# A change to a kernel

A Trainium2 kernel in Tile for eight cores. Each change is traced through the code before it is run; then its result is given, and at the end why.

## The inputs

From the reference program:

~~~python
D_MODEL = 1024
BATCH = 1
SEQ = 512
DEPTH = 1
D_MIX = 2 * D_MODEL
SSD_WIDTH = D_MIX // 2
SSD_HEAD_DIM = 64
SSD_HEADS = SSD_WIDTH // SSD_HEAD_DIM
SSD_GROUPS = 2
SSD_HPG = SSD_HEADS // SSD_GROUPS
SSD_STATE = 128
SSD_CONV = 5
SSD_CHUNK = 64
XBC_WIDTH = SSD_WIDTH + 2 * SSD_GROUPS * SSD_STATE
HG_WIDTH = D_MIX - SSD_WIDTH
HG_EXPAND = 128
HG_HEADS = HG_WIDTH // HG_EXPAND
HG_DK = HG_EXPAND
HG_DV = HG_WIDTH // HG_HEADS
HG_CHUNK = 32
D_FF = 4 * D_MODEL
N_MOD = 6
EPS = 1e-6
LB_FLOOR = 1e-30
IN_SIZES = (SSD_WIDTH, XBC_WIDTH, SSD_HEADS, HG_WIDTH, HG_WIDTH, HG_WIDTH, HG_WIDTH, HG_WIDTH)
D_IN_PROJ = sum(IN_SIZES)
IN_SPLITS = tuple(np.cumsum(IN_SIZES)[:-1].tolist())
kernel_name = "hybrid_ssd_hgrn2_adaln_encoder"
_first_inputs = setup_float32
_narrow_inputs = setup_float32
~~~

The reference program's inputs, by name, type and shape, before any split over the cores:

~~~text
x: bfloat16 [1, 512, 1024]
c: bfloat16 [1, 1024]
ada_w: bfloat16 [1, 1024, 6144]
ada_b: bfloat16 [1, 6144]
norm_mix_w: bfloat16 [1, 1024]
norm_mlp_w: bfloat16 [1, 1024]
w_in: bfloat16 [1, 1024, 7696]
conv_w: bfloat16 [1, 5, 1536]
conv_b: bfloat16 [1, 1536]
dt_bias: bfloat16 [1, 2, 16]
a_log: bfloat16 [1, 2, 16]
d_skip: bfloat16 [1, 16]
ssd_norm_w: bfloat16 [1, 1024]
hg_lower_bounds: bfloat16 [2, 1, 1024]
hg_norm_w: bfloat16 [1, 128]
w_out: bfloat16 [1, 2048, 1024]
w_up: bfloat16 [1, 1024, 4096]
w_down: bfloat16 [1, 4096, 1024]
final_norm_w: bfloat16 [1024]
~~~

## The kernel

This version passes the check below.

~~~python
import numpy as np
import ml_dtypes
import concourse.bass as bass
from concourse import mybir
from concourse.kernels.custom_comms.mesh import (
    tile_mesh_einops_device,
)
BF = mybir.dt.bfloat16
F16 = mybir.dt.float16
F32 = mybir.dt.float32
AF = mybir.ActivationFunctionType
ALU = mybir.AluOpType
AX = mybir.AxisListType
G8 = [list(range(8))]
EPS = 1e-6
FLOOR = 1e-30
LEVELS = [("d", 0), ("f", 1), ("b", 1), ("f", 2), ("b", 2), ("f", 4), ("b", 4), ("f", 8), ("b", 8), ("f", 16), ("b", 16)]
MASKS = [("d", 0), ("f", 1), ("f", 2), ("f", 4), ("b", 1), ("b", 2), ("b", 4), ("b", 8), ("f", 8), ("f", 16), ("b", 16)]
NL = len(LEVELS)
KORD = (0, 2, 1, 3, 4, 7, 5, 6)
LNEXP = "natural_log_exp_and_others"
def input_shard_spec():
    core = ("core_a", "core_b", "hbm")
    return {
        "c": (None, core),
        "ada_w": (None, core, None),
        "dt_bias": (None, None, core),
        "a_log": (None, None, core),
        "d_skip": (None, core),
        "w_up": (None, None, core),
        "w_down": (None, core, None),
    }
def _const_masks():
    s = np.arange(32)[:, None]
    t = np.arange(32)[None, :]
    out = np.zeros((128, NL * 32 + 5 * 128), np.float32)
    for l, (d, h) in enumerate(MASKS):
        if d == "d":
            m = s == t
        else:
            a, b = (s, t) if d == "f" else (t, s)
            m = (a // (2 * h) == b // (2 * h)) & ((a // h) % 2 == 0) & ((b // h) % 2 == 1)
        out[:, l * 32:(l + 1) * 32] = np.tile(m.astype(np.float32), (4, 1))
    o = NL * 32
    out[:, o:o + 128] = np.eye(128, dtype=np.float32)
    u = np.arange(128)[:, None]
    v = np.arange(128)[None, :]
    out[:, o + 128:o + 256] = u <= v
    out[:, o + 256:o + 384] = u >= v
    b, r = u // 64, u % 64
    out[:, o + 384:o + 512] = v == b * 64 + (r % 16) * 4 + r // 16
    out[:, o + 512:o + 640] = v == (u % 32) * 4 + u // 32
    return out.astype(ml_dtypes.bfloat16)
def _const_tri():
    u = np.arange(128)[:, None]
    v = np.arange(128)[None, :]
    return np.concatenate([u <= v, u >= v, u > v, u < v, u >= 0 * v], axis=1).astype(np.float16)
def _const_f32():
    k = np.arange(128)[:, None]
    m = np.arange(128)[None, :]
    return ((k // 4 == m // 4) / 1024.0).astype(np.float32)
def kernel(tc, ins, outs):
    _body(tc, ins, outs)
def _body(tc, ins, outs):
    nc = tc.nc
    x = ins["x"][0]
    ada = ins["ada_w"][0]
    w_in = ins["w_in"][0]
    out = outs[0][0]
    V, S, T, P, Y = nc.vector, nc.scalar, nc.tensor, nc.gpsimd, nc.sync
    cm = nc.inline_tensor(_const_masks(), name="cmasks")
    ct = nc.inline_tensor(_const_tri(), name="ctri")
    cf = nc.inline_tensor(_const_f32(), name="cf32")
    with tc.sbuf_pool(name="sb", bufs=1) as sb, \
         tc.psum_pool(name="ps", bufs=4) as ps, \
         tc.psum_pool(name="psh", bufs=4) as psh, \
         tc.tile_pool(name="dr", bufs=1, space=bass.MemoryType.DRAM) as dr:
        def bank(name, dt=F32, n=512):
            return ps.tile([128, n], dt, name=name, tag="ps")
        def hbank(name):
            return psh.tile([128, 512], F32, name=name, tag="psh")
        S.preload_act_table_set(LNEXP)
        c_sb = sb.tile([128, 1], BF, name="c_sb")
        Y.dma_start(out=c_sb[:], in_=ins["c"][:, :].rearrange("o p -> p o"))
        ada_sb = [sb.tile([128, 2048], BF, name="ada1", tag="t4a"), sb.tile([128, 4096], BF, name="ada2")]
        S.dma_start(out=ada_sb[0][:], in_=ada[:, 0:2048])
        x_sb = sb.tile([128, 4, 1024], BF, name="x_sb", tag="x8")
        xv = x.rearrange("(tb p) d -> p tb d", p=128)
        for tb in range(4):
            (Y if tb % 2 == 0 else S).dma_start(out=x_sb[:, tb, :], in_=xv[:, tb, :])
        o = NL * 32
        cst = sb.tile([128, o + 640], BF, name="cst")
        idt = sb.tile([128, 128], BF, name="idt")
        P.dma_start(out=idt[:], in_=cm[:, o:o + 128])
        J2 = sb.tile([128, 128], F32, name="J2")
        permR = cst[:, o + 512:o + 640]
        permB = cst[:, o + 384:o + 512]
        tri = sb.tile([128, 5, 128], F16, name="tri")
        ident = idt[:]
        mdir = (cst[:, o + 128:o + 256], cst[:, o + 256:o + 384])
        mask = cst[:, 0:o].rearrange("p (l t) -> p l t", t=32)
        T_le, T_ge, L_gt, L_lt, ones16 = (tri[:, i, :] for i in range(5))
        PA, PB = 56, 35
        prmA = sb.tile([PA, 128], BF, name="prmA")
        prmB = sb.tile([PB, 128], BF, name="prmB")
        def rows(name):
            return ins[name][0].rearrange("(r p) -> r p", p=128)
        dtb = sb.tile([128, 4], BF, name="dtb")
        alg = sb.tile([128, 4], BF, name="alg")
        dsk = sb.tile([128, 1], BF, name="dsk")
        P.dma_start(out=dtb[:], in_=ins["dt_bias"][0].rearrange("d h -> (d h)").partition_broadcast(128))
        P.dma_start(out=alg[:], in_=ins["a_log"][0].rearrange("d h -> (d h)").partition_broadcast(128))
        for h in range(2):
            P.dma_start(out=dsk[64 * h:64 * h + 64, :], in_=ins["d_skip"][:, h:h + 1].broadcast_to([64, 1]))
        Y.dma_start(out=prmA[0:48, :], in_=rows("ada_b"))
        Y.dma_start(out=prmA[48:56, :], in_=rows("norm_mix_w"))
        P.dma_start(out=prmB[0:8, :], in_=rows("norm_mlp_w"))
        P.dma_start(out=prmB[8:16, :], in_=rows("ssd_norm_w"))
        P.dma_start(out=prmB[16:17, :], in_=ins["hg_norm_w"][:, :])
        pid = Y.partition_id()
        grp = pid // 4
        wv = w_in.rearrange("(k p) c -> p k c", p=128)
        cols = {"q": pid * 128 + 2576, "ff": pid * 128 + 3600, "fb": pid * 128 + 4624, "i": pid * 128 + 5648,
                "g": pid * 128 + 6672, "z": pid * 128, "x": pid * 128 + 1024, "B": grp * 128 + 2048, "C": grp * 128 + 2304}
        W = {}
        def load_w(n):
            if n != "ff":
                W[n] = sb.tile([128, 8, 128], BF, name="w_" + n)
            Y.dma_start(out=W[n][:], in_=wv[:, :, bass.ds(cols[n], 128)])
        ET = mybir.EngineType
        onesb = sb.tile([128, 128], BF, name="onesb")
        epsb = sb.tile([128, 1], F32, name="epsb")
        on1k = sb.tile([128, 128], BF, name="on1k")
        zed = sb.tile([128, 512], BF, name="zed")
        xps = {}
        def rstd(dst, src, sl=slice(0, 128)):
            S.activation(dst, src, AF.Ln, bias=epsb[sl])
            S.activation(dst, dst, AF.Exp, scale=-0.5)
        PT = sb.tile([128, PA + PB], F32, name="PT")
        def params(nm, src, n0, n1):
            pt_ps = bank("pt_" + nm, BF, 128)
            T.transpose(pt_ps[:, 0:n1 - n0], src[:], ident[0:n1 - n0, 0:n1 - n0])
            if n0:
                S.activation(PT[:, n0:n1], pt_ps[:, 0:n1 - n0], AF.Copy)
            else:
                V.tensor_copy(PT[:, n0:n1], pt_ps[:, 0:n1 - n0])
        cs = sb.tile([128, 1], BF, name="cs")
        def mods(part, b0, b1):
            n = b1 - b0
            mp = bank("mp%d" % part)
            for b in range(b0, b1):
                T.matmul(mp[:, b - b0:b - b0 + 1], ada_sb[part][:, (b - b0) * 128:(b - b0 + 1) * 128], cs[:], start=True, stop=True)
            ml = sb.tile([128, n], F32, name="ml%d" % part)
            if part:
                S.activation(ml[:], mp[:, 0:n], AF.Copy)
                return ml
            V.tensor_copy(ml[:], mp[:, 0:n])
            mg = sb.tile([128, 8, n], F32, name="mg%d" % part)
            tile_mesh_einops_device(tc, mg[:], ml[:], repeat="R p f -> S p R f", replica_groups=G8)
            return mg
        def mods_sum(part, mg, n):
            ms = sb.tile([128, n], F32, name="ms%d" % part)
            V.tensor_reduce(ms[:], mg[:].rearrange("p r c -> p c r"), AX.X, ALU.add)
            return ms
        hT = sb.tile([128, 8, 512], BF, name="hT", tag="t8b")
        with tc.manual_schedule(engines={ET.PE, ET.Activation, ET.DVE, ET.SP}):
            V.memset(zed[:], 0.0)
            V.memset(onesb[:], 1.0 / 128)
            V.memset(epsb[:], EPS)
            V.memset(on1k[:], 1.0 / 1024)
            for nm in ("B", "C", "x"):
                xps[nm] = sb.tile([128, 516], BF, name="xp_" + nm)
                V.memset(xps[nm][:, 0:2], 0.0)
                V.memset(xps[nm][:, 514:516], 0.0)
            def spin(n, dst=None):
                dst = hbank("warm") if dst is None else dst
                for _ in range(n):
                    T.matmul(dst[:], zed[:, 0:128], zed[:], start=True, stop=True)
            ce = sb.tile([128, 1], F32, name="ce")
            S.activation(ce[:], c_sb[:], AF.Exp, scale=-1.0)
            V.tensor_scalar(ce[:], ce[:], 1.0, None, ALU.add)
            V.reciprocal(ce[:], ce[:])
            V.tensor_mul(cs[:], ce[:], c_sb[:])
            spin(8)
            ss = sb.tile([128, 4], F32, name="ss")
            rx = sb.tile([128, 4], F32, name="rx")
            junk = sb.tile([128, 2, 1024], BF, name="junk", tag="t4b")
            xn = sb.tile([128, 4, 1024], BF, name="xn", tag="t8c")
            tps = [ps.tile([128, 2, 512], BF, name="tp%d" % k2, tag="ps") for k2 in range(3)] + [psh.tile([128, 2, 512], BF, name="tp3", tag="psh")]
            def stats(tb):
                if tb % 2:
                    S.activation(junk[:, 1, :], x_sb[:, tb, :], AF.Square, scale=1.0 / 32, accum_out=ss[:, tb:tb + 1])
                else:
                    return V.scalar_tensor_tensor(junk[:, 0, :], x_sb[:, tb, :], 1.0 / 1024, x_sb[:, tb, :], ALU.mult, ALU.mult, accum_out=ss[:, tb:tb + 1])
            def rstat(tb):
                rstd(rx[:, tb:tb + 2], ss[:, tb:tb + 2])
            def xnorm(tb):
                V.tensor_scalar(xn[:, tb, :], x_sb[:, tb, :], rx[:, tb:tb + 1], None, ALU.mult)
            def xpose(tb):
                for k in range(8):
                    T.transpose(tps[k // 2][:, k % 2, tb * 128:(tb + 1) * 128], xn[:, tb, k * 128:(k + 1) * 128], ident)
            mg1 = mods(0, 0, 16)
            stats(0)
            W["ff"] = sb.tile([128, 8, 128], BF, name="w_ff")
            V.tensor_copy(W["ff"][:, 0, 0:1], ss[:, 0:1])
            stats(1)
            stats(2)
            spin(7)
            rstat(0)
            stats(3)
            rstat(2)
            xnorm(0)
            xpose(0)
            xnorm(1)
            params("a", prmA, 0, PA)
            S.preload_act_table_set("sigmoid_and_others")
            xpose(1)
            xnorm(2)
            xpose(2)
            xnorm(3)
            ms1 = mods_sum(0, mg1, 16)
            mod1 = sb.tile([128, 16], F32, name="mod1")
            V.tensor_add(mod1[:], ms1[:], PT[:, 0:16])
            a1 = sb.tile([128, 8], F32, name="a1")
            V.scalar_tensor_tensor(a1[:], mod1[:, 8:16], 1.0, PT[:, 48:56], ALU.add, ALU.mult)
            xpose(3)
            cw, cb = ins["conv_w"][0], ins["conv_b"][:, :]
            Y.dma_start(out=prmB[17:18, :], in_=cb[:, bass.ds(pid * 128, 128)])
            Y.dma_start(out=prmB[20:25, :], in_=cw[:, bass.ds(pid * 128, 128)])
            Y.dma_start(out=prmB[18:20, :], in_=cb[0, 1024:1536].rearrange("(n g p) -> n g p", n=2, g=2)[:, bass.ds(grp, 1), :].rearrange("n g p -> (n g) p"))
            for n in range(2):
                Y.dma_start(out=prmB[25 + 5 * n:30 + 5 * n, :], in_=cw[:, bass.ds(grp * 128 + 1024 + 256 * n, 128)])
            load_w("ff")
            wdt = sb.tile([128, 8, 2], BF, name="wdt")
            Y.dma_start(out=wdt[:], in_=wv[:, :, bass.ds(pid * 2 + 2560, 2)])
            load_w("fb")
            load_w("q")
            Y.dma_start(out=tri[:].rearrange("p a b -> p (a b)"), in_=ct[:, :])
            Y.dma_start(out=cst[:], in_=cm[:, :])
            Y.dma_start(out=J2[:], in_=cf[:, :])
            for n in ("B", "C", "i", "x", "z", "g"):
                load_w(n)
            Y.dma_start(out=ada_sb[1][:], in_=ada[:, 2048:6144])
            wo = sb.tile([128, 16, 1024], BF, name="wo")
            wov = ins["w_out"][0].rearrange("(k p) d -> p k d", p=128)
            for q4 in range(4):
                Y.dma_start(out=wo[:, 4 * q4:4 * q4 + 4, :], in_=wov[:, 4 * q4:4 * q4 + 4, :])
            wu = sb.tile([128, 8, 512], BF, name="wu", tag="x8")
            Y.dma_start(out=wu[:], in_=ins["w_up"][0].rearrange("(k p) f -> p k f", p=128))
            wd = sb.tile([128, 4, 1024], BF, name="wd")
            Y.dma_start(out=wd[:], in_=ins["w_down"][0].rearrange("(k p) d -> p k d", p=128))
            xo = sb.tile([64, 1024], BF, name="xo")
            fnw = sb.tile([128, 256], BF, name="fnw")
            Y.dma_start(out=xo[:], in_=x[bass.ds(pid * 64, 64), :])
            fw = ins["final_norm_w"][:]
            Y.dma_start(out=fnw[:], in_=bass.AP(fw.tensor, fw.offset, [[0, 32], [256, 4], [1, 256]]))
            for k in KORD:
                src = tps[k // 2][:, k % 2, :]
                if k in (2, 3, 7):
                    S.activation(hT[:, k, :], src, AF.Identity, scale=a1[:, k:k + 1], bias=mod1[:, k:k + 1])
                else:
                    V.tensor_scalar(hT[:, k, :], src, a1[:, k:k + 1], mod1[:, k:k + 1], ALU.mult, ALU.add)
        region = tc.manual_schedule(engines={ET.PE, ET.Activation, ET.Pool})
        region.__enter__()
        class Exchange:
            def __init__(self, outs_, sems=None):
                self.ctx = tc.collective(replica_groups=G8, shared_outs=[t[:] for t in outs_], sems=sems or len(outs_))
                self.cc = self.ctx.__enter__()
                self.n = 0
            def send(self, dst, src, acq=None, **kw):
                sem = self.cc.sems[self.n]
                self.n += 1
                inc = self.cc.remote_dma_broadcast_einops(dst, src, remote_sem=sem, **kw)
                self.cc.wait_inc(sem, inc, acquire=[dst if acq is None else acq])
            def close(self):
                self.ctx.__exit__(None, None, None)
        def proj(name):
            p = bank("p_" + name)
            for k in KORD:
                T.matmul(p[:], W[name][:, k, :], hT[:, k, :], start=(k == KORD[0]), stop=(k == KORD[-1]))
                yield
            return p
        def run(g):
            while True:
                try:
                    next(g)
                except StopIteration as e:
                    return e.value
        F, QK = {}, {}
        qT = sb.tile([128, 512], BF, name="qT")
        SL = {"f": (0, 1), "b": (1, 0)}
        for d, n in (("f", "ff"), ("b", "fb")):
            p = run(proj(n))
            F[d, 1] = sb.tile([128, 512], F32, name="f_" + d)
            QK[d] = sb.tile([128, 2, 512], BF, name="qk_" + d)
            S.activation(F[d, 1][:], p[:], AF.Sigmoid)
            S.activation(QK[d][:, SL[d][1], :], p[:], AF.Sigmoid, scale=-1.0)
            V.tensor_scalar(F[d, 1][:], F[d, 1][:], FLOOR, None, ALU.add)
            for h in (1, 2, 4, 8, 16, 32, 64):
                nb = 512 // (2 * h)
                Fr = F[d, h][:].rearrange("p (b r) -> p r b", r=2)
                F[d, 2 * h] = sb.tile([128, nb], F32, name="F_%s%d" % (d, 2 * h))
                V.tensor_mul(F[d, 2 * h][:], Fr[:, 0, :], Fr[:, 1, :])
        dgs = [sb.tile([128, 5, 128], BF, name="dg%d" % ci) for ci in range(3)]
        def diag(ci, on_act):
            for j in range(5):
                sc_ = PT[:, 76 + 5 * ci + j:77 + 5 * ci + j]
                if on_act:
                    S.activation(dgs[ci][:, j, :], ident, AF.Copy, scale=sc_)
                else:
                    P.tensor_scalar(dgs[ci][:, j, :], ident, sc_, 1.0, ALU.mult, ALU.mult)
        p = run(proj("q"))
        S.activation(qT[:], p[:], AF.Copy)
        params("b", prmB, PA, PA + PB)
        K0 = sb.tile([128, 512], BF, name="K0")
        V.tensor_add(K0[:], QK["f"][:, 1, :], QK["b"][:, 0, :])
        V.tensor_mul(QK["b"][:, 1, :], F["b", 1][:], qT[:])
        V.tensor_mul(QK["f"][:, 0, :], F["f", 1][:], qT[:])
        diag(1, True)
        A = {}
        woff = {(0, 1): 0, (0, 2): 6, (0, 3): 10, (1, 1): 12, (1, 2): 18, (1, 3): 22}
        xbc, gate = {}, {}
        def w_dt():
            pdt = bank("p_dt")
            for c in range(4):
                for k in range(8):
                    T.matmul(pdt[:, 2 * c:2 * c + 2], hT[:, k, c * 128:(c + 1) * 128], wdt[:, k, :],
                             start=(c == 0 and k == 0), stop=(k == 7), skip_group_check=True)
                yield
            an = sb.tile([128, 4], F32, name="an")
            S.preload_act_table_set(LNEXP)
            S.activation(an[:], alg[:], AF.Exp)
            zr = sb.tile([128, 4, 4], F32, name="zr")
            zc = sb.tile([128, 16], F32, name="zc")
            dtt = A["dtt"] = sb.tile([128, 4, 4], F32, name="dtt")
            for d in range(2):
                V.tensor_add(zr[:, 2 * d:2 * d + 2, :], pdt[:, 0:8].rearrange("p (c h) -> p h c", h=2),
                             dtb[:, 2 * d:2 * d + 2].unsqueeze(2).broadcast_to([128, 2, 4]))
            zrf = zr[:].rearrange("p r c -> p (r c)")
            V.tensor_scalar(zc[:], zrf, 40.0, None, ALU.min)
            S.activation(zc[:], zc[:], AF.Exp)
            S.activation(zc[:], zc[:], AF.Ln, bias=1.0)
            V.tensor_max(dtt[:].rearrange("p r c -> p (r c)"), zrf, zc[:])
            la = A["la"] = sb.tile([128, 4, 4], F32, name="la")
            V.tensor_mul(la[:], dtt[:], an[:].unsqueeze(2).broadcast_to([128, 4, 4]))
            la16 = A["la16"] = sb.tile([128, 4, 4], F16, name="la16")
            V.tensor_scalar(la[:], la[:], -1.0, -60000.0, ALU.mult, ALU.max)
            V.tensor_copy(la16[:], la[:])
        def w_decay():
            la, la16 = A["la"], A["la16"]
            Rm = sb.tile([128, 4, 4, 128], F16, name="Rm", tag="t4c")
            Dd = A["Dd"] = sb.tile([128, 4, 512], BF, name="Dd", tag="t4d")
            for r in range(4):
                for c in range(4):
                    V.tensor_scalar(Rm[:, r, c, :], T_le if r < 2 else T_ge, la[:, r, c:c + 1], None, ALU.mult)
            for r in range(4):
                sg = bank("sg%d" % r)
                T.matmul(sg[:], L_gt if r < 2 else L_lt, Rm[:, r, :, :].rearrange("p c t -> p (c t)"), start=True, stop=True)
                S.activation(Dd[:, r, :], sg[:], AF.Exp)
                yield
            ee = A["ee"] = sb.tile([128, 2, 512], F32, name="ee", tag="t4f")
            for d in range(2):
                ep = bank("ep%d" % d)
                for c in range(4):
                    for h in range(2):
                        T.matmul(ep[64 * h:64 * h + 64, c * 128:(c + 1) * 128], la16[:, 2 * d + h, c:c + 1].broadcast_to([128, 64]),
                                 (T_le, T_ge)[d], start=True, stop=True)
                S.activation(ee[:, d, :], ep[:], AF.Exp)
                yield
            wp = bank("wp")
            first = True
            for d in range(2):
                for dl in (1, 2, 3):
                    n = 4 - dl
                    o_ = wp[:, woff[d, dl]:woff[d, dl] + 2 * n].rearrange("p (h c) -> p h c", h=2)
                    s0 = 0 if d == 0 else dl
                    lr = la16[:, 2 * d:2 * d + 2, :]
                    T.matmul(o_, (L_gt, L_lt)[d], lr[:, :, s0:s0 + n], start=first, stop=(dl == 1), skip_group_check=True)
                    first = False
                    for m in range(1, dl):
                        b0 = s0 + m if d == 0 else s0 - m
                        T.matmul(o_, ones16, lr[:, :, b0:b0 + n], start=False, stop=(m == dl - 1), skip_group_check=True)
            wx = A["wx"] = sb.tile([128, 24], F32, name="wx")
            S.activation(wx[:], wp[:, 0:24], AF.Exp)
            yield
        def w_proj_x(nm):
            p = yield from proj(nm)
            S.activation(xps[nm][:, 2:514], p[:], AF.Copy)
            if nm != "x":
                diag({"B": 2, "C": 0}[nm], True)
        def w_conv(nm):
            ci = {"x": 0, "B": 1, "C": 2}[nm]
            pc = bank("pc_" + nm)
            for j in range(5):
                T.matmul(pc[:], dgs[ci][:, j, :], xps[nm][:, j:j + 512], start=(j == 0), stop=(j == 4))
                yield
            xbc[nm] = sb.tile([128, 512], BF, name="c_" + nm)
            S.activation(xbc[nm][:], pc[:], AF.Silu, bias=PT[:, 73 + ci:74 + ci])
        vt = sb.tile([128, 4, 128], BF, name="vt")
        def w_v():
            vps = bank("vps")
            for c in range(4):
                for k in range(8):
                    T.matmul(vps[:, c * 128:(c + 1) * 128], hT[:, k, c * 128:(c + 1) * 128], W["i"][:, k, :], start=(k == 0), stop=(k == 7))
                    if k % 4 == 3:
                        yield
            S.activation(vt[:].rearrange("p a b -> p (a b)"), vps[:], AF.Copy)
        def w_scale(ks, on_act):
            for r in ks:
                if on_act:
                    S.activation(wo[:, r, :], wo[:, r, :], AF.Copy, scale=PT[:, 64 + r:65 + r])
                    yield
                else:
                    P.tensor_scalar(wo[:, r, :], wo[:, r, :], PT[:, 64 + r:65 + r], 1.0, ALU.mult, ALU.mult)
        def w_gate(nm):
            p = yield from proj(nm)
            gate[nm] = sb.tile([128, 512], BF, name="gate_" + nm)
            S.activation(gate[nm][:], p[:], AF.Silu)
        def w_mods2():
            ml = mods(1, 16, 48)
            A["mg2"] = sb.tile([128, 8, 32], F32, name="mg2")
            A["rs8"] = sb.tile([128, 8, 64], BF, name="rs8")
            A["rh8"] = sb.tile([128, 8, 64], BF, name="rh8")
            A["cc"] = Exchange([A["mg2"], A["rs8"], A["rh8"]])
            A["cc"].send(A["mg2"][:], ml[:], repeat="R p f -> S p R f")
            yield
        def w_scores():
            sc = A["sc"] = sb.tile([128, 4, 512], BF, name="sc", tag="t4b")
            scd = sb.tile([128, 2, 4, 128], BF, name="scd")
            for j in range(4):
                p = bank("sc%d" % j)
                T.matmul(p[:], xbc["B"][:, j * 128:(j + 1) * 128], xbc["C"][:], start=True, stop=True)
                S.activation(sc[:, j, :], p[:], AF.Copy)
                for d in range(2):
                    V.tensor_mul(scd[:, d, j, :], sc[:, j, j * 128:(j + 1) * 128], mdir[d])
                yield
            Dm = A["Dm"] = sb.tile([128, 4, 4, 128], BF, name="Dm", tag="t4e")
            for r in range(4):
                V.tensor_mul(Dm[:, r, :, :], A["Dd"][:, r, :].rearrange("p (c t) -> p c t", t=128), scd[:, r // 2, :, :])
        def w_xt():
            xtp = bank("xtp", BF)
            for j in range(4):
                T.transpose(xtp[:, j * 128:(j + 1) * 128], xbc["x"][:, j * 128:(j + 1) * 128], ident)
            xt = sb.tile([128, 4, 2, 64], BF, name="xt")
            S.activation(xt[:].rearrange("p c h v -> p (c h v)"), xtp[:], AF.Copy)
            xd = A["xd"] = sb.tile([128, 2, 4, 2, 64], BF, name="xd")
            for d in range(2):
                V.tensor_mul(xd[:, d], xt[:], A["dtt"][:, 2 * d:2 * d + 2, :].rearrange("p h c -> p c h").unsqueeze(3).broadcast_to([128, 4, 2, 64]))
            A["xg"] = {}
            for d in range(2):
                for dl in (1, 2, 3):
                    n = 4 - dl
                    s0 = 0 if d == 0 else dl
                    xg = A["xg"][d, dl] = sb.tile([128, n, 2, 64], BF, name="xg%d%d" % (d, dl))
                    wv_ = A["wx"][:, woff[d, dl]:woff[d, dl] + 2 * n].rearrange("p (h c) -> p c h", h=2)
                    (V, P)[d].tensor_mul(xg[:], xd[:, d, s0:s0 + n], wv_.unsqueeze(3).broadcast_to([128, n, 2, 64]))
            yield
        def w_off(d):
            yo = bank("yo%d" % d)
            first = True
            for dl in (1, 2, 3):
                n = 4 - dl
                s0 = 0 if d == 0 else dl
                for i in range(n):
                    sblk = s0 + i
                    tb = sblk + dl if d == 0 else sblk - dl
                    T.matmul(yo[:, tb * 128:(tb + 1) * 128], A["xg"][d, dl][:, i].rearrange("p h v -> p (h v)"), A["sc"][:, sblk, tb * 128:(tb + 1) * 128],
                             start=first, stop=(dl == 3), skip_group_check=True)
                    first = False
            cs_ = slice(128, 512) if d == 0 else slice(0, 384)
            u = A["u", d] = sb.tile([128, 384], BF, name="u%d" % d)
            A["last"] = V.tensor_mul(u[:], yo[:, cs_], A["ee"][:, d, cs_])
            yield
        def w_ssd():
            ys = bank("ys")
            T.matmul(ys[:], ddsk[:], xbc["x"][:], start=True, stop=False, skip_group_check=True)
            for d in range(2):
                for c in range(4):
                    for h in range(2):
                        T.matmul(ys[64 * h:64 * h + 64, c * 128:(c + 1) * 128], A["xd"][:, d, c, h, :], A["Dm"][:, 2 * d + h, c, :],
                                 start=False, stop=False, skip_group_check=True)
                yield
            for d in range(2):
                T.matmul(ys[:, slice(128, 512) if d == 0 else slice(0, 384)], ident, A["u", d][:], start=False, stop=(d == 1), skip_group_check=True)
            A["ys"] = ys
            yield
        def filler():
            yield from w_dt()
            yield from w_proj_x("B")
            yield from w_proj_x("C")
            yield from w_proj_x("x")
            yield from w_decay()
            yield from w_conv("B")
            yield from w_conv("C")
            yield from w_conv("x")
            yield from w_scores()
            yield from w_xt()
            yield from w_mods2()
            yield from w_gate("z")
            yield from w_v()
            yield from w_scale((6,), True)
            yield from w_gate("g")
            S.preload_act_table_set(LNEXP)
            yield from w_off(0)
            yield from w_off(1)
            for r in (5, 7):
                V.tensor_scalar(wo[:, r, :], wo[:, r, :], PT[:, 64 + r:65 + r], None, ALU.mult)
        fil = filler()
        def fill(n):
            for _ in range(n):
                if next(fil, "end") == "end":
                    return
        qv = {"f": QK["f"][:, 0, :], "b": QK["b"][:, 1, :], "d": qT[:]}
        kv = {"f": QK["f"][:, 1, :], "b": QK["b"][:, 0, :], "d": K0[:]}
        msk = sb.tile([128, 12, 4, 32], BF, name="msk")
        def update(d, h):
            eng = V if d == "f" or h >= 64 else P
            nb = 512 // (2 * h)
            full = QK[d][:]
            t = bass.AP(full.tensor, full.offset + h, [full.ap[0], [512 - h, 2], [2 * h, nb], [1, h]])
            Fr = F[d, h][:].rearrange("p (b r) -> p r b", r=2)
            eng.tensor_mul(t, t, Fr.unsqueeze(3).broadcast_to([128, 2, nb, h]))
        smf, smb, smx = hbank("smf"), hbank("smb"), hbank("smx")
        where = {("d", 0): (smf, 0), ("f", 1): (smf, 1), ("f", 2): (smf, 2), ("f", 4): (smf, 3),
                 ("b", 1): (smb, 0), ("b", 2): (smb, 1), ("b", 4): (smb, 2), ("b", 8): (smb, 3),
                 ("f", 8): (smx, 0), ("f", 16): (smx, 1), ("b", 16): (smx, 2)}
        def small(d, h):
            bk, l = where[d, h]
            for c in range(4):
                for g in range(4):
                    oo = c * 128 + 32 * g
                    T.matmul(bk[32 * g:32 * g + 32, l * 128 + c * 32:l * 128 + c * 32 + 32], kv[d][:, oo:oo + 32], qv[d][:, oo:oo + 32], start=True, stop=True)
        def apply_mask(bk, li, n):
            V.tensor_mul(msk[:, li:li + n, :, :], bk[:, 0:n * 128].rearrange("p (l c t) -> p l c t", l=n, t=32),
                         mask[:, li:li + n, :].unsqueeze(2).broadcast_to([128, n, 4, 32]))
        def mid(d, h):
            for b in range(512 // (2 * h)):
                lo, hi = 2 * h * b, 2 * h * b + h
                s0, t0 = (lo, hi) if d == "f" else (hi, lo)
                cix = s0 // 128
                T.matmul(at_d[s0 % 128:s0 % 128 + h, cix * 128 + t0 % 128:cix * 128 + t0 % 128 + h],
                         kv[d][:, s0:s0 + h], qv[d][:, t0:t0 + h], start=True, stop=True)
        ddsk = sb.tile([128, 128], BF, name="ddsk")
        dskf = sb.tile([128, 1], F32, name="dskf")
        fill(8)
        for h in (1, 2, 4, 8, 16):
            small("b", h)
            update("b", h)
            small("f", h)
            update("f", h)
            if h == 1:
                small("d", 0)
            if h == 4:
                apply_mask(smf, 0, 4)
            if h == 16:
                apply_mask(smb, 4, 4)
                apply_mask(smx, 8, 3)
            fill(6)
            if h == 4:
                P.tensor_copy(dskf[:], dsk[:])
                P.tensor_scalar(ddsk[:], ident, dskf[:], 1.0, ALU.mult, ALU.mult)
        at_d = hbank("at_d")
        for h in (32, 64):
            for d in ("b", "f"):
                mid(d, h)
                update(d, h)
            fill(6)
        run(w_scale((0, 1, 2, 3, 4), False))
        cps = hbank("cps")
        for l in range(NL):
            T.matmul(cps[:, 0:128], ident, msk[:, l, :, :].rearrange("p c t -> p (c t)"), start=(l == 0), stop=(l == NL - 1))
        at1 = hbank("at1")
        for i, (d, sblk, tblk) in enumerate((("b", 1, 0), ("b", 3, 2), ("f", 0, 1), ("f", 2, 3))):
            T.matmul(at1[:, i * 128:(i + 1) * 128], kv[d][:, sblk * 128:sblk * 128 + 128], qv[d][:, tblk * 128:tblk * 128 + 128], start=True, stop=True)
        update("b", 128)
        update("f", 128)
        cmp_ = sb.tile([128, 128], BF, name="cmp_")
        V.tensor_copy(cmp_[:], cps[:, 0:128])
        a1s = sb.tile([128, 4, 128], BF, name="a1s")
        S.activation(a1s[:].rearrange("p a b -> p (a b)"), at1[:], AF.Copy)
        region.__exit__(None, None, None)
        region = tc.manual_schedule(engines={ET.PE, ET.Activation, ET.Pool, ET.DVE})
        region.__enter__()
        fill(6)
        atv = at_d[:].rearrange("p (c t) -> p c t", t=128)
        for g in range(4):
            T.matmul(atv[32 * g:32 * g + 32, :, 32 * g:32 * g + 32], ident[:, 32 * g:32 * g + 32],
                     cmp_[:].rearrange("p (c t) -> p c t", t=32), start=True, stop=True)
        a_d = sb.tile([128, 4, 128], BF, name="a_d")
        S.activation(a_d[:].rearrange("p a b -> p (a b)"), at_d[:], AF.Copy)
        a2s = {}
        for d in ("f", "b"):
            at2 = hbank("at2" + d)
            for i in range(2):
                s0, t0 = (i * 128, 256) if d == "f" else (256 + i * 128, 0)
                T.matmul(at2[:, i * 256:(i + 1) * 256], kv[d][:, s0:s0 + 128], qv[d][:, t0:t0 + 256], start=True, stop=True)
            a2s[d] = sb.tile([128, 2, 256], BF, name="a2s" + d)
            if d == "f":
                S.activation(a2s[d][:].rearrange("p a b -> p (a b)"), at2[:], AF.Copy)
            else:
                V.tensor_copy(a2s[d][:].rearrange("p a b -> p (a b)"), at2[:])
        fill(100)
        yh = [hbank("yh%d" % t) for t in range(2)]
        def hg_out(t):
            for c in range(2):
                T.matmul(yh[t][:, c * 128:(c + 1) * 128], vt[:, 2 * t + c, :], a_d[:, 2 * t + c, :], start=(c == 0), stop=False, skip_group_check=True)
            for i, (sblk, tblk) in enumerate(((1, 0), (3, 2), (0, 1), (2, 3))):
                if tblk // 2 == t:
                    T.matmul(yh[t][:, (tblk % 2) * 128:(tblk % 2) * 128 + 128], vt[:, sblk, :], a1s[:, i, :], start=False, stop=False, skip_group_check=True)
            d = "bf"[t]
            for i in range(2):
                T.matmul(yh[t][:, 0:256], vt[:, i if d == "f" else 2 + i, :], a2s[d][:, i, :], start=False, stop=(i == 1), skip_group_check=True)
        ssd = w_ssd()
        next(ssd)
        next(ssd)
        next(ssd)
        hg_out(0)
        hg_out(1)
        sqh = sb.tile([128, 512], BF, name="sqh")
        for t in range(2):
            S.activation(sqh[:, 256 * t:256 * t + 256], yh[t][:, 0:256], AF.Square)
        yz = sb.tile([128, 512], BF, name="yz")
        V.tensor_mul(yz[:], A["ys"][:], gate["z"][:])
        rs8, rh8 = A["rs8"][:], A["rh8"][:]
        A["cc"].send(rs8, yz[:].rearrange("p (s t) -> p s t", t=64), rearrange="R p S f -> S p R f")
        gg = sb.tile([128, 512], BF, name="gg")
        V.tensor_scalar(gg[:], gate["g"][:], PT[:, 72:73], None, ALU.mult)
        mg2 = A["mg2"]
        ms2 = mods_sum(1, mg2, 32)
        mod2 = sb.tile([128, 32], F32, name="mod2")
        V.tensor_add(mod2[:], ms2[:], PT[:, 16:48])
        m2b = sb.tile([128, 32], BF, name="m2b")
        V.tensor_copy(m2b[:], mod2[:])
        yw = sb.tile([128, 512], F32, name="yw")
        for t in range(2):
            V.tensor_mul(yw[:, 256 * t:256 * t + 256], yh[t][:, 0:256], gg[:, 256 * t:256 * t + 256])
        a2 = sb.tile([128, 8], F32, name="a2")
        rh = sb.tile([128, 512], F32, name="rh")
        yg = sb.tile([128, 512], BF, name="yg")
        mhs = [hbank("mh%d" % t) for t in range(2)]
        hv = [slice(256 * t, 256 * t + 256) for t in range(2)]
        for t in range(2):
            T.matmul(mhs[t][:, 0:256], onesb[:], sqh[:, hv[t]], start=True, stop=True)
        for t in range(2):
            S.activation(rh[:, hv[t]], mhs[t][:, 0:256], AF.Ln, bias=epsb[:])
        for t in range(2):
            S.activation(rh[:, hv[t]], rh[:, hv[t]], AF.Exp, scale=-0.5)
            V.tensor_mul(yg[:, hv[t]], yw[:, hv[t]], rh[:, hv[t]])
        V.scalar_tensor_tensor(a2[:], mod2[:, 16:24], 1.0, PT[:, 56:64], ALU.add, ALU.mult)
        bu = sb.tile([128, 4], F32, name="bu")
        sqs = sb.tile([128, 8, 64], BF, name="sqs")
        A["cc"].send(rh8, yg[:].rearrange("p (s t) -> p s t", t=64), rearrange="R p S f -> S p R f")
        A["cc"].close()
        xot_ps = bank("xot_ps", BF)
        for k in range(8):
            T.transpose(xot_ps[:, 64 * k:64 * k + 64], xo[:, 128 * k:128 * k + 128], ident[0:64, 0:64])
        bu_ps = bank("bu_ps")
        for f in range(4):
            for k in range(8):
                T.matmul(bu_ps[:, f:f + 1], wu[:, k, f * 128:(f + 1) * 128], m2b[:, 8 + k:9 + k],
                         start=(f == 0 and k == 0), stop=(k == 7), skip_group_check=True)
        xoT = sb.tile([128, 8, 64], BF, name="xoT")
        S.activation(sqs[:], rs8[:], AF.Square)
        V.tensor_copy(bu[:], bu_ps[:, 0:4])
        h2a = sb.tile([128, 4, 8, 2, 64], BF, name="h2a", tag="t8b")
        rba = sb.tile([128, 8, 64], F32, name="rba")
        prs = [sb.tile([128, 8, 256], BF, name="pr%d" % hb, tag="t4" + "cd"[hb]) for hb in range(2)]
        oas = [sb.tile([128, 8, 256], BF, name="oa%d" % hb, tag="t4" + "ef"[hb]) for hb in range(2)]
        c2 = Exchange([h2a, rba] + prs + oas, sems=13)
        def oproj(dst, c0, lhs, k0, cs_):
            for c in cs_:
                for i in range(8):
                    T.matmul(dst[:, 64 * (c - c0):64 * (c - c0) + 64], wo[:, k0 + i, 128 * c:128 * c + 128], lhs[:, i, :],
                             start=(c == c0 and i == 0), stop=(i == 7), skip_group_check=True)
        def scale_wu(eng, ks):
            for k in ks:
                if eng is S:
                    S.activation(wu[:, k, :], wu[:, k, :], AF.Copy, scale=a2[:, k:k + 1])
                else:
                    eng.tensor_scalar(wu[:, k, :], wu[:, k, :], a2[:, k:k + 1], 1.0, ALU.mult, ALU.mult)
        po_s = [bank("po_s%d" % h) for h in range(2)]
        spin(1, po_s[0])
        oproj(po_s[0], 0, rs8, 0, (0, 1))
        pm = bank("pm")
        for i in range(8):
            T.matmul(pm[:, 0:64], on1k[:], sqs[:, i, :], start=(i == 0), stop=(i == 7))
        rs = sb.tile([128, 64], F32, name="rs")
        rstd(rs[:], pm[:, 0:64])
        S.activation(xoT[:].rearrange("p k t -> p (k t)"), xot_ps[:], AF.Copy)
        scale_wu(P, (5, 6, 7))
        scale_wu(V, (0, 1, 2))
        scale_wu(S, (3, 4))
        oproj(po_s[0], 0, rs8, 0, (2, 3))
        oproj(po_s[1], 4, rs8, 0, (4, 5))
        sg = sb.tile([128, 8, 64], F32, name="sg")
        g1 = mod2[:, 0:8].unsqueeze(2).broadcast_to([128, 8, 64])
        rsg = sb.tile([128, 8, 64], F32, name="rsg")
        xg = sb.tile([128, 8, 64], F32, name="xg")
        x1b = sb.tile([128, 8, 64], BF, name="x1b")
        xq = sb.tile([128, 8, 64], BF, name="xq")
        po_h = [hbank("po_h%d" % h) for h in range(4)]
        kh = [slice(0, 4), slice(4, 8)]
        def rsgm(h):
            V.tensor_mul(rsg[:, kh[h]], rs[:].unsqueeze(1).broadcast_to([128, 4, 64]), g1[:, kh[h]])
        def sgm(h):
            V.tensor_mul(sg[:, kh[h]], po_s[h][:, 0:256].rearrange("p (k t) -> p k t", t=64), rsg[:, kh[h]])
        def sga(h):
            V.tensor_add(sg[:, kh[h]], sg[:, kh[h]], xoT[:, kh[h]])
        def piece(h):
            ks = slice(2 * h, 2 * h + 2)
            V.tensor_mul(xg[:, ks], po_h[h][:, 0:128].rearrange("p (k t) -> p k t", t=64), g1[:, ks])
            V.tensor_add(x1b[:, ks], xg[:, ks], sg[:, ks])
            S.activation(xq[:, ks], x1b[:, ks], AF.Square)
            c2.send(h2a[:, h].rearrange("p r k t -> p r (k t)"), x1b[:, ks].rearrange("p k t -> p (k t)"), repeat="R p f -> S p R f")
        rsgm(0)
        sgm(0)
        sga(0)
        for h in (0, 1):
            oproj(po_h[h], 2 * h, rh8, 8, (2 * h, 2 * h + 1))
        oproj(po_s[1], 4, rs8, 0, (6, 7))
        for h in (2, 3):
            oproj(po_h[h], 2 * h, rh8, 8, (2 * h, 2 * h + 1))
        piece(0)
        rsgm(1)
        piece(1)
        sgm(1)
        sga(1)
        piece(2)
        piece(3)
        g2b = sb.tile([128, 1024], BF, name="g2b", tag="t4a")
        for h in range(2):
            g_ps = bank("g_ps%d" % h)
            for j in range(4):
                k = 24 + 4 * h + j
                T.matmul(g_ps[:, 128 * j:128 * j + 128], m2b[:, k:k + 1].broadcast_to([128, 128]), ident, start=True, stop=True)
            S.activation(g2b[:, 512 * h:512 * h + 512], g_ps[:], AF.Copy)
        x1 = sb.tile([128, 2, 256], BF, name="x1")
        xr_ps = bank("xr_ps")
        for hb in range(2):
            for k in range(8):
                q, j = k // 2, k % 2
                T.matmul(xr_ps[32 * q:32 * q + 32, 256 * hb + 128 * j:256 * hb + 128 * j + 128], x1b[:, k, 32 * hb:32 * hb + 32], ident, start=True, stop=True)
        S.activation(x1[:].rearrange("p h c -> p (h c)"), xr_ps[:], AF.Copy)
        for f in range(4):
            V.tensor_mul(wd[:, f, :], wd[:, f, :], g2b[:])
        ub = sb.tile([128, 4, 4, 128], BF, name="ub")
        uvs = sb.tile([128, 4, 512], F32, name="uvs", tag="t8c")
        rls = sb.tile([128, 4, 512], BF, name="rls", tag="t4b")
        pu = [hbank("pu%d" % f) for f in range(4)]
        def up(f, hs):
            for h in hs:
                for j in range(2):
                    T.matmul(pu[f][:], wu[:, 2 * h + j, f * 128:(f + 1) * 128], h2a[:, h, :, j, :], start=(h == 0 and j == 0), stop=(h == 3 and j == 1))
        for f in range(2):
            up(f, (0,))
        pj = bank("pj")
        for k in range(8):
            T.matmul(pj[:, 0:64], on1k[:], xq[:, k, :], start=(k == 0), stop=(k == 7))
        rb = sb.tile([128, 64], F32, name="rb")
        rstd(rb[:], pj[:, 0:64])
        c2.send(rba[:], rb[:], repeat="R p f -> S p R f")
        for f in (2, 3):
            up(f, (0,))
        for f in range(4):
            up(f, (1,))
        for f in range(4):
            up(f, (2, 3))
        def square(f):
            rv = rls[:, f, :].rearrange("p (s b i) -> p b s i", s=8, b=4)
            V.tensor_mul(ub[:, f, :, :].rearrange("p b (s i) -> p b s i", s=8), rv, rv)
        for f in range(4):
            V.tensor_mul(uvs[:, f, :], pu[f][:], rba[:].rearrange("p r t -> p (r t)"))
            S.activation(rls[:, f, :], uvs[:, f, :], AF.Relu, bias=bu[:, f:f + 1])
            if f:
                square(f - 1)
        square(3)
        s2 = sb.tile([128, 2], F32, name="s2")
        r2 = sb.tile([128, 2], F32, name="r2")
        jk2 = sb.tile([128, 256], F32, name="jk2")
        obs = [sb.tile([128, 256], BF, name="ob%d" % hb) for hb in range(2)]
        ov = out.rearrange("(r h t) (q c) -> h (t q) r c", h=2, t=32, q=4)
        acc = []
        pds = {}
        def down(hb, b2, dh, fs):
            if fs[0] == 0:
                pds[hb, b2, dh] = bank("pd%d%d%d" % (hb, b2, dh))
            for f in fs:
                T.matmul(pds[hb, b2, dh][:], ub[:, f, 2 * hb + b2, :], wd[:, f, 512 * dh:512 * dh + 512], start=(f == 0), stop=(f == 3))
            if fs[-1] == 3:
                dst = pts[hb][:, b2, 2 * dh:2 * dh + 2, :]
                src = pds[hb, b2, dh][:].rearrange("p (q c) -> p q c", q=2)
                if dh:
                    S.activation(dst, src, AF.Copy)
                    c2.send(prs[hb][64 * b2:64 * b2 + 64], pts[hb][:, b2], rearrange="R (S i) a c -> S (a i) R c", sizes={"i": 16})
                else:
                    V.tensor_copy(dst, src)
        accs = [hbank("acc%d" % n) for n in range(2)]
        halves = (slice(0, 64), slice(64, 128))
        def residual(hb):
            T.matmul(accs[hb][:, 0:256], permR, x1[:, hb, :], start=True, stop=False, skip_group_check=True)
        def gather(hb, sl):
            for r in range(8):
                T.matmul(accs[hb][sl, 0:256], permB[sl, sl], prs[hb][sl, r, :], start=False, stop=(r == 7), skip_group_check=True)
        def finish(hb):
            S.activation(jk2[:], accs[hb][:, 0:256], AF.Square, accum_out=s2[:, hb:hb + 1])
            pj2 = bank("pj2%d" % hb)
            T.matmul(pj2[:, 0:1], J2[:], s2[:, hb:hb + 1], start=True, stop=True)
            rstd(r2[:, hb:hb + 1], pj2[:, 0:1])
            V.scalar_tensor_tensor(obs[hb][:], accs[hb][:, 0:256], r2[:, hb:hb + 1], fnw[:], ALU.mult, ALU.mult)
            for sl in halves:
                c2.send(oas[hb][sl], obs[hb][sl], repeat="R p f -> S p R f")
        def store(hb, sl, eng):
            eng.dma_start(out=ov[hb, sl], in_=oas[hb][sl])
        pts = [sb.tile([128, 2, 4, 256], BF, name="pt%d" % hb, tag="t4" + "ab"[hb]) for hb in range(2)]
        for f in range(4):
            for b2, dh in ((0, 0), (0, 1), (1, 0), (1, 1)):
                down(0, b2, dh, (f,))
        for b2 in range(2):
            for dh in range(2):
                down(1, b2, dh, (0, 1, 2, 3))
        residual(0)
        gather(0, slice(0, 128))
        finish(0)
        residual(1)
        for sl in halves:
            gather(1, sl)
        finish(1)
        for hb in range(2):
            for sl in halves:
                store(hb, sl, (S, Y)[hb])
        c2.close()
        region.__exit__(None, None, None)
~~~

## The check

Each version is built for the chip and then run in the instruction-level simulator with its race detector on. The run must end, and the outputs must be finite and agree with the reference within bounds. A version can fail by a data race, a semaphore race, a deadlock, NaN or inf, wrong values, a read of memory that it has not written, or a refusal by the build. The simulator fills memory that was never written with NaN and refuses most reads of bytes that still belong to an earlier tile. Tile gives a tile its slot at its first write; tiles of one tag take their slots in the order in which the code first writes them, while other ready work may be reordered; a deadlock over slots is found when the kernel is built.

## Change 1, to the kernel above

~~~diff
--- before.py
+++ after.py
@@ -666,7 +666,7 @@
         rba = sb.tile([128, 8, 64], F32, name="rba")
         prs = [sb.tile([128, 8, 256], BF, name="pr%d" % hb, tag="t4" + "cd"[hb]) for hb in range(2)]
         oas = [sb.tile([128, 8, 256], BF, name="oa%d" % hb, tag="t4" + "ef"[hb]) for hb in range(2)]
-        c2 = Exchange([h2a, rba] + prs + oas, sems=13)
+        c2 = Exchange([h2a, rba] + prs + oas, sems=14)
         def oproj(dst, c0, lhs, k0, cs_):
             for c in cs_:
                 for i in range(8):
@@ -735,12 +735,6 @@
                 T.matmul(g_ps[:, 128 * j:128 * j + 128], m2b[:, k:k + 1].broadcast_to([128, 128]), ident, start=True, stop=True)
             S.activation(g2b[:, 512 * h:512 * h + 512], g_ps[:], AF.Copy)
         x1 = sb.tile([128, 2, 256], BF, name="x1")
-        xr_ps = bank("xr_ps")
-        for hb in range(2):
-            for k in range(8):
-                q, j = k // 2, k % 2
-                T.matmul(xr_ps[32 * q:32 * q + 32, 256 * hb + 128 * j:256 * hb + 128 * j + 128], x1b[:, k, 32 * hb:32 * hb + 32], ident, start=True, stop=True)
-        S.activation(x1[:].rearrange("p h c -> p (h c)"), xr_ps[:], AF.Copy)
         for f in range(4):
             V.tensor_mul(wd[:, f, :], wd[:, f, :], g2b[:])
         ub = sb.tile([128, 4, 4, 128], BF, name="ub")
@@ -761,6 +755,12 @@
         c2.send(rba[:], rb[:], repeat="R p f -> S p R f")
         for f in (2, 3):
             up(f, (0,))
+        xr_ps = bank("xr_ps")
+        for hb in range(2):
+            for k in range(8):
+                q, j = k // 2, k % 2
+                T.matmul(xr_ps[32 * q:32 * q + 32, 256 * hb + 128 * j:256 * hb + 128 * j + 128], x1b[:, k, 32 * hb:32 * hb + 32], ident, start=True, stop=True)
+        S.activation(x1[:].rearrange("p h c -> p (h c)"), xr_ps[:], AF.Copy)
         for f in range(4):
             up(f, (1,))
         for f in range(4):
@@ -791,18 +791,25 @@
                 src = pds[hb, b2, dh][:].rearrange("p (q c) -> p q c", q=2)
                 if dh:
                     S.activation(dst, src, AF.Copy)
-                    c2.send(prs[hb][64 * b2:64 * b2 + 64], pts[hb][:, b2], rearrange="R (S i) a c -> S (a i) R c", sizes={"i": 16})
                 else:
                     V.tensor_copy(dst, src)
+                if hb and b2:
+                    sl = slice(64 + 32 * dh, 96 + 32 * dh)
+                    c2.send(prs[1][sl], pts[1][:, 1, 2 * dh:2 * dh + 2], rearrange="R (S i) a c -> S (a i) R c", sizes={"i": 16})
+                elif dh:
+                    c2.send(prs[hb][64 * b2:64 * b2 + 64], pts[hb][:, b2], rearrange="R (S i) a c -> S (a i) R c", sizes={"i": 16})
         accs = [hbank("acc%d" % n) for n in range(2)]
         halves = (slice(0, 64), slice(64, 128))
         def residual(hb):
             T.matmul(accs[hb][:, 0:256], permR, x1[:, hb, :], start=True, stop=False, skip_group_check=True)
-        def gather(hb, sl):
+        def gather(hb, to, sl):
             for r in range(8):
-                T.matmul(accs[hb][sl, 0:256], permB[sl, sl], prs[hb][sl, r, :], start=False, stop=(r == 7), skip_group_check=True)
+                T.matmul(accs[hb][to, 0:256], permB[sl, to], prs[hb][sl, r, :], start=False, stop=(r == 7), skip_group_check=True)
         def finish(hb):
             S.activation(jk2[:], accs[hb][:, 0:256], AF.Square, accum_out=s2[:, hb:hb + 1])
+            if hb == 0:
+                residual(1)
+                gather(1, halves[0], halves[0])
             pj2 = bank("pj2%d" % hb)
             T.matmul(pj2[:, 0:1], J2[:], s2[:, hb:hb + 1], start=True, stop=True)
             rstd(r2[:, hb:hb + 1], pj2[:, 0:1])
@@ -819,11 +826,10 @@
             for dh in range(2):
                 down(1, b2, dh, (0, 1, 2, 3))
         residual(0)
-        gather(0, slice(0, 128))
+        gather(0, slice(0, 128), slice(0, 128))
         finish(0)
-        residual(1)
-        for sl in halves:
-            gather(1, sl)
+        for sl in (slice(64, 96), slice(96, 128)):
+            gather(1, halves[1], sl)
         finish(1)
         for hb in range(2):
             for sl in halves:
~~~

### Trace

1. The diff, hunk by hunk.
 - `sems=13` becomes `sems=14` on `c2`.
 - The `xr_ps` block (bank of tag `ps`, 16 matmuls, copy into `x1`) leaves its place after `g_ps`.
 - The same block reappears after `up(f, (0,))` for f = 2, 3.
 - `down`: the send for `hb=1, b2=1` is split in two, into `prs[1][64:96]` and `prs[1][96:128]`. The other sends stay on `dh=1`.
 - `gather` takes an output slice `to` apart from the input slice `sl`.
 - `finish(0)` now issues `residual(1)` and `gather(1, halves[0], halves[0])` after its Square.
 - The tail: `gather(0, 0:128, 0:128)`, `finish(0)`, then `gather(1, halves[1], sl)` for `sl` = 64:96 and 96:128.

2. Does the semaphore count fit? `send` takes `self.cc.sems[self.n]` and increments `n`. The calls are four `piece` sends (0 to 3), one `rba` (4), `prs` sends, and four `oas` sends. For `hb=0`, `dh=1` fires at b2 = 0 and 1, giving two. For `hb=1`, b2 = 0 gives one at `dh=1`, and b2 = 1 gives one at each `dh`, so two. That is 4 + 1 + 5 + 4 = 14, with the last index 13. Each semaphore serves one send and one `wait_inc`, so no increment can satisfy another wait. The constant matches.

3. Are the shapes and rows of the split send right? The old source `pts[hb][:, b2]` is [128, 4, 256]. With S = 8, i = 16, a = 4, `(a i)` is 64 partitions. The new source `pts[1][:, 1, 2*dh:2*dh+2]` is [128, 2, 256], so `(a i)` is 32, equal to the length of `sl`. For `dh=0`, a = 0, 1 lands on row 64 + 16a + i, that is 64 to 95. For `dh=1`, local a = 0, 1 lands on 96 + 16a + i, which is 64 + 16(a+2) + i. Every row holds what the single send put there.

4. Is each source written before it is sent? For `dh=0`, `V.tensor_copy(dst, src)` writes `pts[1][:, 1, 0:2]` and the send is now after the if/else. For `dh=1`, `S.activation(dst, src, AF.Copy)` writes `[:, 1, 2:4]`, bytes the first send does not read. For `hb=0`, and for `hb=1, b2=0`, the `elif dh` send still follows both halves. Tile's tracked dependencies order these reads after the writes.

5. Does moving `xr_ps` break a slot or a read? Tag `ps` has four banks. The first-write order was `g_ps0, g_ps1, xr_ps, pj`; it is now `g_ps0, g_ps1, pj, xr_ps`. Before `pj`, `po_s` banks are released by `sgm`, `pm` by `rstd(rs)`, and each `g_ps` by its copy into `g2b`. All of those readers stand earlier on their engines. On PE, `xr_ps` follows `pj`; on ScalarE the `x1` copy follows `rstd(rb)`, which needs only `pj`. No cycle forms. `x1b` was completed by `piece(3)` and nothing overwrites it. `x1` is first read by `residual(0)`, well after the copy. The four `pd0..` banks wait only for readers already issued.

6. Can the move inside `finish(0)` hang? PE now waits for `prs[1][0:64]` before the `pj20` matmul. Its sends are in `down(1, 0, 1)`, issued before `finish(0)` on all cores, and none of them needs an `oas` transfer. The first output exchange may be later, but no core waits on a result of that exchange in order to send `prs`. `accs[1]` has its own bank of tag `psh`, so PE writes there do not meet the Square or `scalar_tensor_tensor` reads of `accs[0]`. This closes.

7. Is the arithmetic of the split gather complete? `permB` row u maps to column `b*64 + (r % 16)*4 + r // 16`. Rows 64 to 95 fill columns 64 + 4i + {0, 1}, and rows 96 to 127 fill 64 + 4i + {2, 3}. The operand `permB[64:96, 64:128]` is 32 × 64, the moving one is [32, 256], and the output is [64, 256] at partition 64. Both passes touch all 64 output partitions: the first adds zeros at the columns it does not own, and the second does likewise. `residual(1)` has `start=True` over all 128 partitions and 256 columns, so the written bits are set and `start=False` adds. The first pass ends with `stop` at r = 7, but the Trainium skill (PSUM) states that `last_mm` has no observable effect. Values would be right if the writes are kept apart in time.

8. Are they kept apart? The old tail ran `gather(1, 0:64)` into output partitions 0:64 and `gather(1, 64:128)` into 64:128. These are different row positions but different quadrants. The new tail runs eight matmuls whose operands begin at SBUF partition 64 with K = 32, then eight whose operands begin at partition 96 with K = 32. Both write `accs[1][64:128, 0:256]`: same bank, same quadrants 2 and 3, same addresses. The row tile is set by the operands' start partition, so the tiles are rows 64 and 96 of one tiling.

9. What orders matmul r = 7 of `sl` = 64:96 before r = 0 of `sl` = 96:128? Both are on PE, so only queue order does. The TensorE page describes matmuls of distinct row groups running concurrently, with starts about 4 ns apart. The Trainium skill (PSUM) states that two TensorE writes from different row tiles of one tiling mode into one bank × quadrant raise `PSUM_COLLISION`, or give silently wrong sums at small widths; these are 256 columns wide. Tile emits no semaphore between these two TensorE instructions; its queue order is not enough across these row tiles.

10. Could the acquire of `prs[1][96:128]` separate them? That wait concerns the arrival of remote data, not completion of the earlier matmuls. If both pieces have landed while PE was in `finish(0)`, the second group follows back to back. Nothing printed orders the two groups.

11. Do other new pairs share this? `gather(1, halves[0], halves[0])` writes quadrants 0 and 1 from rows 0:64, while the later groups write quadrants 2 and 3, so bank × quadrant differs. `residual(1)` uses all 128 rows, hence no separate row tile. `xr_ps` matmuls use K = 128 throughout. The 64:96 and 96:128 pair is the only new one.

12. Weighing: semaphores, shapes, slots, sums and progress all close. The remaining fault is the pair of row tiles accumulating into the same bank and quadrants with queue order alone, which would be reported as a PSUM conflict between unordered writes. Whether the detector models row-tile overlap is not visible, so a pass remains possible. The forecast is a data race at `gather(1, halves[1], slice(96, 128))`.

Verdict before the run: it fails with a data race (chance of passing: 39 in 100).

### Result

The version failed with a data race.

~~~text
concourse.bass_interp.WorkerRaceCondition: Worker process crashed during simulation: 2 (exit code 1), 4 (exit code 1), 5 (exit code 1), 6 (exit code 1), 7 (exit code 1), 8 (exit code 1)
Worker 2 raised bass_rust.PsumBankConflict: PSUM bank conflict (core 1): PE WRITE(acc1_1446) and the earlier PE WRITE(acc1_1446) both use PSUM bank 4, partitions 64-95, and nothing orders them: the earlier instruction is PE instruction #1695 and engine PE is only synchronized with PE instructions through #1660. PSUM collision: two Tensor Engine matmuls from different row tiles (stationary operands at SBUF partitions 64 and 96, tiling mode 32x64) write the same PSUM bank quadrant (partitions 64-127 and 64-127) without ordering. The PE array runs different row tiles of one tiling mode concurrent [cut]
Prior Instruction I-1542 :  PE Matmult out=[dt.float32@acc1_1446_set+32768:[[512, 64], [1, 256]]] in=[dt.bfloat16@pr1_1147_set+132864:[[2048, 32], [1, 256]], dt.bfloat16@cst_116_set+64288:[[992, 32], [1, 64]]] start_tensor_calc=False stop_tensor_calc=True tile_size=(32, 64) tile_position=(64, 64) ldweights=False  layer=timed_kernel
Current Instruction I-1543 :  PE Matmult wait:S[DMAHOSTGEN0_88]>=80 out=[dt.float32@acc1_1446_set+32768:[[512, 64], [1, 256]]] in=[dt.bfloat16@pr1_1147_set+196608:[[2048, 32], [1, 256]], dt.bfloat16@cst_116_set+96032:[[992, 32], [1, 64]]] start_tensor_calc=False stop_tensor_calc=False tile_size=(32, 64) tile_position=(96, 64) ldweights=False  layer=timed_kernel
Prior Instruction Traceback:
File "kernel.py", line 63, in kernel
_body(tc, ins, outs)
File "kernel.py", line 832, in _body
gather(1, halves[1], sl)
File "kernel.py", line 807, in gather
T.matmul(accs[hb][to, 0:256], permB[sl, to], prs[hb][sl, r, :], start=False, stop=(r == 7), skip_
~~~

## Trying a fix

Steps 8 and 9 found it: instruction #1695 (I-1542) is r = 7 of `slice(64, 96)`, I-1543 is r = 0 of `slice(96, 128)`. Both write `acc1`, partitions 64-127, from 32x64 row tiles 64 and 96. The second pass must leave row tile 96; zero weights over rows 64:96 allow that.

~~~diff
--- before.py
+++ after.py
@@ -736,4 +736,5 @@
             S.activation(g2b[:, 512 * h:512 * h + 512], g_ps[:], AF.Copy)
         x1 = sb.tile([128, 2, 256], BF, name="x1")
+        V.tensor_copy(zed[96:128, 0:64], permB[96:128, 64:128])
         for f in range(4):
             V.tensor_mul(wd[:, f, :], wd[:, f, :], g2b[:])
@@ -803,7 +804,8 @@
         def residual(hb):
             T.matmul(accs[hb][:, 0:256], permR, x1[:, hb, :], start=True, stop=False, skip_group_check=True)
-        def gather(hb, to, sl):
+        def gather(hb, to, sl, w=None):
+            w = permB[sl, to] if w is None else w
             for r in range(8):
-                T.matmul(accs[hb][to, 0:256], permB[sl, to], prs[hb][sl, r, :], start=False, stop=(r == 7), skip_group_check=True)
+                T.matmul(accs[hb][to, 0:256], w, prs[hb][sl, r, :], start=False, stop=(r == 7), skip_group_check=True)
         def finish(hb):
             S.activation(jk2[:], accs[hb][:, 0:256], AF.Square, accum_out=s2[:, hb:hb + 1])
@@ -829,6 +831,6 @@
         gather(0, slice(0, 128), slice(0, 128))
         finish(0)
-        for sl in (slice(64, 96), slice(96, 128)):
-            gather(1, halves[1], sl)
+        gather(1, halves[1], slice(64, 96))
+        gather(1, halves[1], halves[1], zed[64:128, 0:64])
         finish(1)
         for hb in range(2):
~~~

The second pass now has K = 64 from partition 64, so no two row tiles of one tiling mode share a quadrant. Its weights are zero over rows 64:96, whose data has landed, so the sums stay exact. `zed` was last read by `spin(1, po_s[0])`, and its reuse takes no space. The remaining risk is that the detector also objects to a 64-row tile after a 32-row tile; `residual(1)` before the 32-row pass drew no such report. Chance of passing: 82 in 100.

The patched version passed the check.

The run confirms that the detector accepts a 64-row pass after the 32-row pass, though the patched version was not run on a chip. It cures the fault: row tile 96 is gone from the tail, and the split sends and both partial passes stay. "The second pass must leave row tile 96" is too strict: a bank of its own, added in later, would also separate the writes.

## Why change 1 failed

The rule that decides the case is in the Trainium skill (PSUM): different row tiles of one tiling mode may not write one bank and quadrant at once, and software has to order them. Before the change, the row tiles at 0 and 64 of `gather(1, sl)` wrote separate quadrants, which protected these lines.

A run of the failing version on a chip could fail too: the PSUM page reports error 1004, measured at four or more fp32 columns per matmul, and these are 256 wide.

The trace in hindsight. The forecast before the run was right, by the right cause; steps 8 to 10 decided it and hold. Step 7's sums and step 2's count of 14 sends hold as well.

Step 12's doubt, whether the detector models row-tile overlap, is settled: it does. The patched version keeps the split sends, the moved `xr_ps` and the early `gather(1, halves[0], halves[0])`, and passed.

To carry over. When two matmuls write the same PSUM bank and quadrant, as when an accumulation is split along its contraction partitions, check whether they run in different row tiles of one tiling mode; if they do, TensorE queue order, or a wait for input data that does not depend on the first write, does not order them.
